# A change to a kernel

A Trainium2 kernel in Tile. Each change is traced through the code before it is run; then its result is given, and at the end why.

## The inputs

From the reference program:

~~~python
D_MODEL = 1024
BATCH = 1
SEQ = 512
DEPTH = 2
N_HEADS = 16
HEAD_DIM = 64
ATTN_WIDTH = N_HEADS * HEAD_DIM
DILATED_PATTERNS = ((128, 1), (512, 4), (2048, 16))
N_GROUPS = len(DILATED_PATTERNS)
FOX_Q_BLOCK = 128
ROT_DIM = HEAD_DIM // 4
ROPE_THETA = 500000.0
D_FF = -(-8 * D_MODEL // (3 * 256)) * 256
RMS_EPS = 1e-6
NEG_INF = -1e30
N_MIXERS = 2
N_A_LAYERS = (DEPTH + 1) // 2
N_B_LAYERS = DEPTH // 2
N_LRU = (DEPTH + 1) // 2
N_RET = DEPTH // 2
D_RNN = 3 * D_MODEL // 2
N_GATE_BLOCKS = 16
BLOCK_W = D_RNN // N_GATE_BLOCKS
CONV_W = 4
C_RG = 8.0
RET_HEADS = D_MODEL // 256
QK_HEAD = 256
V_HEAD = 2 * QK_HEAD
QK_DIM = RET_HEADS * QK_HEAD
V_DIM = RET_HEADS * V_HEAD
CHUNK = 128
ROPE_BASE = 10000.0
GN_EPS = 1e-5
_drawn_inputs = setup_inputs
def setup_inputs(seed=0):
    out = dict(first_inputs(seed))
    for name, value in second_inputs(seed + 1).items():
        if name != "x":
            out[name + "_2"] = value
    return out
def setup_inputs(seed=0):
    import zlib
    import numpy as np
    out = dict(_drawn_inputs(seed))
    spreads = {}
    factors = {'a_norm': 3.685, 'b_norm': 3.298, 'lru_b_a_2': 8.0, 'lru_b_x_2': 7.492}
    for name, (base, spread) in spreads.items():
        noise = np.random.default_rng([zlib.crc32(name.encode()), seed]).standard_normal(out[name].shape)
        drawn = base * np.exp(spread * noise) if base else spread * noise
        out[name] = __import__('jax').numpy.asarray(drawn.astype(out[name].dtype))
    for name, factor in factors.items():
        out[name] = (out[name] * factor).astype(out[name].dtype)
    return out
~~~

## The kernel

This version passes the check below. Parts that the changes do not touch are left out, as marked.

~~~python
import math
from contextlib import ExitStack, contextmanager
import numpy as np
import concourse.bass as bass
import concourse.tile as tile
from concourse import bass_isa, mybir
from concourse._compat import with_exitstack
F32 = mybir.dt.float32
F32R = mybir.dt.float32r
AF = mybir.ActivationFunctionType
ALU = mybir.AluOpType
RED = bass_isa.ReduceOp
P = 128
S = 512
HALF = S // 2
D = 1024
KC = D // P
NPAIR = 8
NF = 22
DFF = NF * P
DRNN = 1536
NCH = DRNN // P
RMS_EPS = 1e-6
GN_EPS = 1e-5
NEG = -1e30
UNIT = 1024
_PAR = {}
# ... lines 28 to 35 left out
NPAR = _npar
_CST = {}
# ... lines 38 to 44 left out
NCST = _ncst
NKEEP = 384
NUNITS = 352 + 12 + 16 + 8
PSB = {"mm": 3, "sc": 2, "pv": 2, "sm": 1}
CYCLE = ("mm", "sc", "pv", "mm", "sc", "pv", "mm")
@with_exitstack
def block_kernel(ctx: ExitStack, tc: tile.TileContext, xT, wall, par_d, cst_d, outT, rec):
    nc = tc.nc
    V, A, G, T = nc.vector, nc.scalar, nc.gpsimd, nc.tensor
    keep = ctx.enter_context(tc.tile_pool(name="keep", bufs=1))
    hp = ctx.enter_context(tc.tile_pool(name="hp", bufs=1))
    wp = ctx.enter_context(tc.tile_pool(name="wp", bufs=3))
    small = ctx.enter_context(tc.tile_pool(name="small", bufs=6))
    pp = ctx.enter_context(tc.tile_pool(name="pp", bufs=1, space=bass.MemoryType.PSUM))
    uid = [0]
    where = {}
    def nm(s):
        uid[0] += 1
        return f"{s}{uid[0]}"
    @contextmanager
    def room(name, **tags):
        with tc.tile_pool(name=name, bufs=1) as pool:
            was = {t: where.get(t) for t in tags}
            for t, n in tags.items():
                where[t] = (pool, n)
            yield
            where.update(was)
    def gen(tag, dt=F32, cols=S):
        pool, n = where[tag]
        return pool.tile([P, cols], dt, tag=tag, name=nm(tag), bufs=n)
    ctx.enter_context(room("base", x=16, t=5, c=4, n=4))
    turn = [0]
    def psum(tag="mm"):
        if tag == "any":
            turn[0] += 1
            tag = CYCLE[turn[0] % len(CYCLE)]
        return pp.tile([P, S], F32, tag=tag, name=nm("ps"), bufs=PSB[tag])
    def sm(n):
        return small.tile([P, n], F32, tag=f"sm{n}", name=nm("sm"))
    def f32(t):
        return t.bitcast(F32)
    units = {}
    wpos = [0]
    def issue(u):
        if u in units or u >= NUNITS:
            return
        raw = wp.tile([P, UNIT], F32, tag="wr", name=nm("wr"), bufs=2)
        hi = wp.tile([P, UNIT], F32R, tag="wh", name=nm("wh"))
        nc.sync.dma_start(raw, wall[u])
        A.copy(hi, raw)
        lo = wp.tile([P, UNIT], F32R, tag="wl", name=nm("wl"))
        V.tensor_tensor(lo, raw, f32(hi), ALU.subtract)
        units[u] = (hi, lo)
    def wget(spec, width=P):
        a = wpos[0]
        wpos[0] += width
        u, c = a // UNIT, a % UNIT
        assert c + width <= UNIT
        rec.append((a, width, spec))
        issue(u)
        issue(u + 1)
        hi, lo = units[u]
        return hi[:, c : c + width], lo[:, c : c + width]
    def wblk(name, k, c0, width=P):
        return wget((name, k * P, c0), width)
    def mm3(o, w, x, start, stop):
        T.matmul(o, w[0], x[0], start=start, stop=False)
        T.matmul(o, w[0], x[1], start=False, stop=False)
        T.matmul(o, w[1], x[0], start=False, stop=stop)
    def proj(name, c0, xs, tag="any", o=None, tok=None):
        first = o is None
        if first:
            o = psum(tag)
        n = len(xs)
        for k in range(n):
            w = wblk(name, k, c0)
            if tok is None:
                mm3(o, w, xs[k], k == 0, k == n - 1)
            else:
                ts_ = slice(tok * HALF, (tok + 1) * HALF)
                mm3(o[:, ts_], w, [x[:, ts_] for x in xs[k]], k == 0 and first, k == n - 1 and not first)
        return o
    cst = keep.tile([P, NKEEP], F32, tag="cst", name="cst")
    par = keep.tile([P, NPAR], F32, tag="par", name="par")
    def C(name):
        o, n = _CST[name]
        return cst[:, o : o + n]
    def pcol(name, i):
        o, _ = _PAR[name]
        return par[:, o + i : o + i + 1]
    ident, ones = C("ident"), C("ones")
    h = [hp.tile([P, S], F32, tag=f"h{k}", name=f"h{k}") for k in range(KC)]
# ... lines 137 to 140 left out
    nc.gpsimd.dma_start(cst, cst_d[:, :NKEEP])
    def load_const(name, i=0, tag="c"):
        o, _ = _CST[name]
        t = gen(tag)
        nc.gpsimd.dma_start(t, cst_d[:, o + i * S : o + (i + 1) * S])
        return t
    def split(src, gcol, tag):
        hi = gen(tag, F32R)
        lo = gen(tag, F32R)
        split_to((hi, lo), src, gcol)
        return hi, lo
    def split_to(parts, src, gcol, sl=slice(None)):
        hi, lo, src = parts[0][:, sl], parts[1][:, sl], src[:, sl]
        if gcol is None:
            A.copy(hi, src)
            V.tensor_tensor(lo, src, f32(hi), ALU.subtract)
        else:
            A.activation(hi, src, AF.Copy, scale=gcol)
            V.scalar_tensor_tensor(lo, src, gcol, f32(hi), ALU.mult, ALU.subtract)
    class SumSq:
        def __init__(self, n=S):
            self.acc, self.n = None, n
        def add(self, src, scale=None):
            sq = gen("n")[:, : self.n]
            if scale is None:
                A.activation(sq, src, AF.Square)
            else:
                A.activation(sq, src, AF.Square, scale=scale)
            if self.acc is None:
                self.acc = sq
            else:
                G.tensor_tensor(self.acc, self.acc, sq, ALU.add)
    def colsums(accs, perm=False):
        o = psum("sm")
        ls = [a[:, t * P : (t + 1) * P] for a in accs for t in range(a.shape[1] // P)]
        if perm:
            v = accs[0].rearrange("p (l c) -> p c l", c=4)
            ls += [v[:, c, :] for c in range(4)]
        for t, l in enumerate(ls):
            T.matmul(o[:, t : t + 1], l, ones[:, 0:1], start=(t == 0), stop=(t == len(ls) - 1), skip_group_check=True)
        return o[:, : len(ls)]
    def rsqrt_cols(v, n):
        s = sm(8)[:, :n]
        A.sqrt(s, v)
        r = sm(8)[:, :n]
        V.reciprocal(r, s)
        t = sm(8)[:, :n]
        V.tensor_tensor(t, r, r, ALU.mult)
        V.tensor_tensor(t, t, v, ALU.mult)
        V.tensor_scalar(t, t, -0.5, 1.5, ALU.mult, ALU.add)
        r2 = small.tile([P, 8], F32, tag="rc", name=nm("rc"))[:, :n]
        V.tensor_tensor(r2, r, t, ALU.mult)
        return r2
    def bcast(rc, rb):
        n = rb.shape[1] // P
        dg = gen("n")
        for t in range(n):
            V.tensor_scalar(dg[:, t * P : (t + 1) * P], ident, rc[:, t : t + 1], None, ALU.mult)
        o = psum("sm")
        T.matmul(o[:, : n * P], ones, dg[:, : n * P], start=True, stop=True)
        A.copy(rb, o[:, : n * P])
        return rb
    def make_r(acc, n, eps, perm=False, rb=None, tag="c"):
        o = colsums([acc], perm)
        m = o.shape[1]
        v = sm(8)[:, :m]
        V.tensor_scalar(v, o, 1.0 / n, eps, ALU.mult, ALU.add)
        rc = rsqrt_cols(v, m)
        if rb is None:
            rb = gen(tag)
        return bcast(rc, rb), rc
    xs = []
    ss = SumSq()
    for k in range(KC):
        xs.append(split(h[k], pcol("a_norm", k), "x"))
        ss.add(h[k])
    rb, rc = make_r(ss.acc, D, RMS_EPS, perm=True)
    rotc, rots = load_const("rotc"), load_const("rots")
    V.tensor_tensor(rotc, rotc, rb, ALU.mult)
    V.tensor_tensor(rots, rots, rb, ALU.mult)
    shuf = [8 + i for i in range(8)] + list(range(8)) + list(range(16, 32))
    def pv_(t):
        return t.rearrange("p (l c) -> p c l", c=4)
    def cv_(t):
        return t.rearrange("p (c l) -> p c l", c=4)
    def rot_evac(o, permuted):
        a, b = gen("t"), gen("t")
        V.tensor_tensor(a, o, rotc, ALU.mult)
        V.stream_shuffle(b, o, shuf)
        G.tensor_tensor(b, b, rots, ALU.mult)
        q = gen("q")
        if permuted:
            V.tensor_tensor(cv_(q), pv_(a), pv_(b), ALU.add)
        else:
            V.tensor_tensor(q, a, b, ALU.add)
        return q
    def v_tile(tag, n, ws, order, rcol):
        vt = gen(tag, cols=4 * n * 192)
        v4 = vt.rearrange("p (t q x) -> p t q x", t=4, x=192)
        for t in range(4):
            G.memset(v4[:, t, :, 64:128], 1.0)
        po = [psum(), psum()]
        for k in range(KC):
            w = wget((ws, k), 256)
            for t in range(4):
                l = [(pv_(x)[:, t, :] if order else x[:, t * P : (t + 1) * P]) for x in xs[k]]
                mm3(po[t // 2][:, (t % 2) * 256 : (t % 2 + 1) * 256], l, w, k == 0 and t % 2 == 0, k == KC - 1 and t % 2 == 1)
        for t in range(4):
            src = po[t // 2][:, (t % 2) * 256 : (t % 2 + 1) * 256].rearrange("p (q e d) -> p q e d", q=n, e=2)
            dst = v4[:, t].rearrange("p q (e d) -> p q e d", e=3)[:, :, 0:3:2, :]
            A.activation(dst, src, AF.Copy, scale=rcol(t))
        return v4
    def finish(pvps):
        rd, ov = gen("u"), gen("u")
        A.copy(rd[0:64], pvps[0][64:128])
        A.copy(rd[64:128], pvps[1][0:64])
        V.reciprocal(rd, rd)
        V.tensor_tensor(ov[0:64], pvps[0][0:64], rd[0:64], ALU.mult)
        V.tensor_tensor(ov[64:128], pvps[1][64:128], rd[64:128], ALU.mult)
        return ov
    def resid(m, o, gname, ss, xs):
        V.tensor_tensor(h[m], o, h[m], ALU.add)
        if xs is not None:
            xs.append(split(h[m], pcol(gname, m), "x"))
            ss.add(h[m])
    def out_part(name, ys, k0, k1, gname=None, ss=None, xs=None):
        for m in range(KC):
            o = psum()
            for k in range(k0, k1):
                mm3(o, wblk(name, k, m * P), ys[k], k == k0, k == k1 - 1)
            resid(m, o, gname, ss, xs)
    room1 = room("p1", o=10, q=12, v0=2, v1=2, s=2, u=5, mk=1)
    room1.__enter__()
    mk = gen("mk", cols=640)
    mo_ = _CST["mask0"][0]
    nc.gpsimd.dma_start(mk, cst_d[:, mo_ : mo_ + 640])
    mask0, mask1, mask2 = mk[:, :384], mk[:, 384:512], mk[:, 512:640]
    ovT = []
    v0 = None
    W4 = (64, 64, 64, 32)
    for p in range(NPAIR):
        qk = []
        for g in (1, 2, 0):
            q = rot_evac(proj("a_w_in", g * 3072 + p * P, xs, "mm"), True)
            k = rot_evac(proj("a_w_in", g * 3072 + 1024 + p * P, xs, "mm"), g > 0)
            qk.append((q, k))
        qk = [qk[2], qk[0], qk[1]]
        ps_ = []
        for hh in range(2):
            r = slice(64 * hh, 64 * hh + 64)
            s = gen("s", cols=1920)
            s1, s2, sa, sb = s[:, 0:512], s[:, 512:1024], s[:, 1024:1536], s[:, 1536:1920]
            for g, dst, mk in ((1, s1, mask1), (2, s2, mask2)):
                o = psum("sc")
                q, k = qk[g]
                for c in range(4):
                    cs = slice(c * P, (c + 1) * P)
# ... lines 298 to 322 left out
            sv = s[:, 0:1024].rearrange("p (g x) -> p g x", g=2)
            V.tensor_tensor(sv, sv, mb.unsqueeze(1).to_broadcast([P, 2, S]), ALU.subtract)
            mbv = cv_(mb)
            for j in range(4):
                V.tensor_tensor(sj[j], sj[j], mbv[:, :, 32 * j : 32 * j + W4[j]], ALU.subtract)
            A.activation(s[:, :1920], s[:, :1920], AF.Exp)
            ps_.append((s1, s2, sj))
        v1 = v_tile("v1", 2, ("v12", p), True, lambda t: rc[:, 4 + t : 5 + t])
        if p % 2 == 0:
            v0 = v_tile("v0", 2, ("v0", p), False, lambda t: rc[:, t : t + 1])
        pvps = []
        for hh in range(2):
            s1, s2, sj = ps_[hh]
            vs_ = slice(64 * hh, 64 * hh + 128)
            pvp = psum("pv")
            for g, src in ((1, s1), (2, s2)):
                for c in range(4):
                    cs = slice(c * P, (c + 1) * P)
                    T.matmul(pvp[:, cs], v1[:, c, g - 1, vs_], src[:, cs], start=(g == 1 and c == 0), stop=False, skip_group_check=True)
            pvv = cv_(pvp)
            for j in range(4):
                T.matmul(pvv[:, :, 32 * j : 32 * j + W4[j]], v0[:, j, p % 2, vs_], sj[j], start=False, stop=(j == 3), skip_group_check=True)
            pvps.append(pvp)
        ov = finish(pvps)
        hi, lo = gen("o", F32R), gen("o", F32R)
        A.copy(pv_(hi), cv_(ov))
        V.tensor_tensor(pv_(lo), cv_(ov), pv_(f32(hi)), ALU.subtract)
        ovT.append((hi, lo))
        if p == 4:
            out_part("a_w_out", ovT, 0, 4)
    out_part("a_w_out", ovT, 4, 6)
    ss0, nxs = SumSq(), []
    out_part("a_w_out", ovT, 6, 8, "ffn0", ss0, nxs)
    xs = nxs
    room1.__exit__(None, None, None)
    def ffn(i, ss, xs, after):
        rb, _ = make_r(ss.acc, D, RMS_EPS)
        with room(f"f{i}", a=28):
            for half in range(2):
                act = []
                for f in range(half * 11, half * 11 + 11):
                    og = proj(f"gu{i}", f * P, xs)
                    gs = gen("t")
                    V.tensor_tensor(gs, og, rb, ALU.mult)
                    A.activation(gs, gs, AF.Silu)
                    ou = proj(f"gu{i}", DFF + f * P, xs)
                    us = gen("t")
                    V.tensor_tensor(us, ou, rb, ALU.mult)
                    V.tensor_tensor(us, us, gs, ALU.mult)
                    act.append(split(us, None, "a"))
                for m in range(KC):
                    o = psum("any")
                    for k in range(11):
                        mm3(o, wblk(f"down{i}", half * 11 + k, m * P), act[k], k == 0, k == 10)
                    V.tensor_tensor(h[m], o, h[m], ALU.add)
                    if half == 1:
                        after(m)
    ss, nxs = SumSq(), []
    def after0(m):
        nxs.append(split(h[m], pcol("b_norm", m), "x"))
        ss.add(h[m])
    ffn(0, ss0, xs, after0)
    xs = nxs
    rb, rc = make_r(ss.acc, D, RMS_EPS)
    rb8 = gen("c")
    V.tensor_scalar(rb8, rb, 0.125, None, ALU.mult)
    zps = psum("sc")
    wz = wget(("z",), P)
    wpos[0] += UNIT - P
    for k in range(KC):
        cs = slice(16 * k, 16 * k + 16)
        mm3(zps[:16, :], [w[:, cs] for w in wz], xs[k], k == 0, k == KC - 1)
    z16 = gen("t")[:16]
    A.copy(z16, zps[:16])
    zt = psum("sc")
    for t in range(4):
        T.transpose(zt[:, 16 * t : 16 * t + 16], z16[:, t * P : (t + 1) * P], ident[:16, :16])
    z = sm(64)
    b_f = par[:, _PAR["b_f"][0] : _PAR["b_f"][0] + 16]
    for t in range(4):
        cs = slice(16 * t, 16 * t + 16)
        V.scalar_tensor_tensor(z[:, cs], zt[:, cs], rc[:, t : t + 1], b_f, ALU.mult, ALU.add)
    def log1p_exp_negabs(z, u, w, t):
# ... lines 406 to 420 left out
    V.tensor_tensor(nlf, nlf, z, ALU.subtract)
    cps = psum("sc")
    for t in range(4):
        cs = slice(16 * t, 16 * t + 16)
        for u in range(t + 1):
            T.matmul(cps[:, cs], C("tri") if u == t else ones, nlf[:, 16 * u : 16 * u + 16], start=(t == 0 and u == 0),
                     stop=(t == 3 and u == 3), skip_group_check=True)
    ncol = keep.tile([P, 64], F32, tag="ncol", name="ncol")
    V.tensor_copy(ncol, cps[:, :64])
    room2 = room("p2", o=12, q=8, v0=2, s=3, u=6, fm=1)
    room2.__enter__()
    foxmask = load_const("foxmask", tag="fm")
    ovT = []
    JO = (0, 512, 896, 1152, 1280)
    for p in range(NPAIR):
        q, k = gen("q"), gen("q")
        V.tensor_tensor(q, proj("b_w_in", p * P, xs, "mm"), rb8, ALU.mult)
        V.tensor_tensor(k, proj("b_w_in", 1024 + p * P, xs, "mm"), rb, ALU.mult)
        ps_ = []
        for hh in range(2):
            r = slice(64 * hh, 64 * hh + 64)
            hd = 2 * p + hh
            s = gen("s", cols=1280)
            sj = [s[:, JO[j] : JO[j + 1]] for j in range(4)]
# ... lines 445 to 460 left out
            for j in range(4):
                V.tensor_tensor(sj[j], sj[j], mb[:, j * P :], ALU.subtract)
            A.activation(s, s, AF.Exp)
            ps_.append(sj)
        if p % 2 == 0:
            v0 = v_tile("v0", 2, ("vb", p), False, lambda t: rc[:, t : t + 1])
        pvps = []
        for hh in range(2):
            sj = ps_[hh]
            pvp = psum("pv")
            for j in range(4):
                T.matmul(pvp[:, j * P :], v0[:, j, p % 2, 64 * hh : 64 * hh + 128], sj[j], start=(j == 0), stop=(j == 3), skip_group_check=True)
            pvps.append(pvp)
        ovT.append(split(finish(pvps), None, "o"))
        if p == 5:
            out_part("b_w_out", ovT, 0, 5)
    out_part("b_w_out", ovT, 5, 6)
    ss1, nxs = SumSq(), []
    out_part("b_w_out", ovT, 6, 8, "ffn1", ss1, nxs)
    xs = nxs
    room2.__exit__(None, None, None)
    fin = keep.tile([P, 16], F32, tag="fin", name="fin")
    gF, gF0 = fin[:, 0:8], fin[:, 8:16]
    o1, o2 = _PAR["final"][0], _PAR["pre0"][0]
    V.tensor_copy(gF, par[:, o1 : o1 + 8])
    V.tensor_tensor(gF0, par[:, o1 : o1 + 8], par[:, o2 : o2 + 8], ALU.mult)
    ss, ss2, nxs = SumSq(), SumSq(), []
    def after1(m):
        nxs.append(split(h[m], gF0[:, m : m + 1], "x"))
        ss.add(h[m])
        ss2.add(h[m], gF[:, m : m + 1])
    ffn(1, ss1, xs, after1)
    xs = nxs
    co = colsums([ss.acc, ss2.acc])
    v = sm(8)
    V.tensor_scalar(v, co[:, :8], 1.0 / D, None, ALU.mult)
    v1 = sm(8)[:, :4]
    V.tensor_scalar(v1, v[:, :4], RMS_EPS, None, ALU.add)
    r1 = rsqrt_cols(v1, 4)
    v2 = sm(8)[:, :4]
    V.tensor_tensor(v2, r1, r1, ALU.mult)
    V.tensor_tensor(v2, v2, v[:, 4:8], ALU.mult)
    V.tensor_scalar(v2, v2, RMS_EPS, None, ALU.add)
    r2 = rsqrt_cols(v2, 4)
    V.tensor_tensor(r2, r2, r1, ALU.mult)
    r12 = bcast(r2, gen("c"))
    r1b = bcast(r1, gen("c"))
    for m in range(KC):
        V.scalar_tensor_tensor(h[m], h[m], gF[:, m : m + 1], r1b, ALU.mult, ALU.mult)
    lo_ = _PAR["lam"][0]
    lam = par[:, lo_ : lo_ + 12]
    c8 = keep.tile([P, 12], F32, tag="c8", name="c8")
    nc8 = keep.tile([P, 12], F32, tag="nc8", name="nc8")
# ... lines 514 to 518 left out
    V.tensor_scalar(nc8, c8, -1.0, None, ALU.mult)
    xb = [None] * NCH
    xsp = [None] * NCH
    hs = [None] * NCH
    def lru_x(j):
        o = proj("lru_in", j * P, xs)
        t = gen("t")
        V.tensor_tensor(t, o, r12, ALU.mult)
        y = gen("y")
        V.tensor_scalar(y, t, pcol("conv_w", 36 + j), pcol("conv_b", j), ALU.mult, ALU.add)
        for i in (1, 2, 3):
            V.scalar_tensor_tensor(y[:, i:], t[:, : S - i], pcol("conv_w", (3 - i) * 12 + j), y[:, i:], ALU.mult, ALU.add)
        xb[j] = y
        xsp[j] = split(y, None, "xs")
    WIN = ((0, 1), (0, 1, 2), (1, 2))
    def lru_gates(q):
        rs, is_ = [], []
        for g, bias in (("wa", "b_a"), ("wx", "b_x")):
            for a in range(3):
                o = psum("any")
                for n, b in enumerate(WIN[a]):
                    mm3(o, wget((g, 3 * q + b, 3 * q + a)), xsp[3 * q + b], n == 0, n == len(WIN[a]) - 1)
                t = gen("ri")
                A.activation(t, o, AF.Sigmoid, bias=pcol(bias, 3 * q + a))
                (rs if g == "wa" else is_).append(t)
        for a in range(3):
            j = 3 * q + a
            V.tensor_tensor(is_[a], is_[a], xb[j], ALU.mult)
        als, ths = [], []
        for a in range(3):
            j = 3 * q + a
            al, th = gen("ri"), gen("ri")
            A.activation(al, rs[a], AF.Exp, scale=nc8[:, j : j + 1])
            A.activation(th, rs[a], AF.Tanh, scale=c8[:, j : j + 1])
            a2 = rs[a]
            A.activation(a2, al, AF.Square)
            V.scalar_tensor_tensor(th, a2, 1.0, th, ALU.add, ALU.mult)
            als.append(al)
            ths.append(th)
        for a in range(3):
            A.sqrt(ths[a], ths[a])
        for a in range(3):
            V.tensor_tensor(ths[a], ths[a], is_[a], ALU.mult)
            t = gen("hs")
            V.tensor_tensor_scan(t, als[a], ths[a], 0.0, ALU.mult, ALU.add)
            hs[3 * q + a] = t
    room3 = room("p3", hs=12)
    room3.__enter__()
    with room("p3a", y=7, xs=12, ri=14):
        for q in range(5):
            if q < 4:
                for j in range(3 * q, 3 * q + 3):
                    lru_x(j)
            if q > 0:
                lru_gates(q - 1)
    room3b = room("p3b", ys=24, os=8)
    room3b.__enter__()
    ys = []
    for j in range(NCH):
        o = proj("lru_in", DRNN + j * P, xs)
        t = gen("t")
        V.tensor_tensor(t, o, r12, ALU.mult)
        A.activation(t, t, AF.Silu)
        V.tensor_tensor(t, t, hs[j], ALU.mult)
        ys.append(split(t, None, "ys"))
    def post_proj(name, ys, tag, tok, os):
        ss = SumSq(HALF)
        ts_ = slice(tok * HALF, (tok + 1) * HALF)
        for m in range(KC):
            o = psum("any")
            n = len(ys)
            for k in range(n):
                mm3(o[:, :HALF], wblk(name, k, m * P), [y[:, ts_] for y in ys[k]], k == 0, k == n - 1)
            if tok == 0:
                os.append(gen(tag))
            A.copy(os[m][:, ts_], o[:, :HALF])
            ss.add(os[m][:, ts_])
        rb = gen("n")[:, :HALF]
        make_r(ss.acc, D, RMS_EPS, rb=rb)
        return rb
    os, xs = [], []
    rb, rcs = gen("c"), []
    for tok in range(2):
        ts_ = slice(tok * HALF, (tok + 1) * HALF)
        rp = post_proj("lru_out", ys, "os", tok, os)
        ss = SumSq(HALF)
        for m in range(KC):
            V.scalar_tensor_tensor(os[m][:, ts_], os[m][:, ts_], pcol("post0", m), rp, ALU.mult, ALU.mult)
            V.tensor_tensor(h[m][:, ts_], h[m][:, ts_], os[m][:, ts_], ALU.add)
            if tok == 0:
                xs.append((gen("x", F32R), gen("x", F32R)))
            split_to(xs[m], h[m], pcol("pre1", m), ts_)
            ss.add(h[m][:, ts_])
        _, rc = make_r(ss.acc, D, RMS_EPS, rb=rb[:, ts_])
        rcs += [rc[:, 0:1], rc[:, 1:2]]
    room3b.__exit__(None, None, None)
    room3.__exit__(None, None, None)
    cosr, sinr = load_const("cos"), load_const("sin")
    V.tensor_tensor(cosr, cosr, rb, ALU.mult)
    V.tensor_tensor(sinr, sinr, rb, ALU.mult)
    def rot_half(o1, o2):
        a, b = gen("t"), gen("t")
        V.tensor_tensor(a, o1, cosr, ALU.mult)
        V.tensor_tensor(b, o1, sinr, ALU.mult)
        c, d = gen("t"), gen("t")
        V.tensor_tensor(c, o2, sinr, ALU.mult)
        V.tensor_tensor(d, o2, cosr, ALU.mult)
        G.tensor_tensor(a, a, c, ALU.subtract)
        G.tensor_tensor(d, d, b, ALU.add)
        return split(a, None, "q"), split(d, None, "q")
    def v_part(hd, vps, ts_):
        for kk in range(KC):
            w = wblk("ret_in", kk, 2048 + hd * 512, 512)
            for t in ts_:
                l = [x[:, t * P : (t + 1) * P] for x in xs[kk]]
                mm3(vps[t], l, w, kk == 0, kk == KC - 1)
    room4 = room("p4", y1=16)
    room4.__enter__()
    room4a = room("p4a", q=11, v=9, sc=8, dec=1)
    room4a.__enter__()
    y1 = []
    for hd in range(4):
        cq = (hd * 256, hd * 256 + P, 1024 + hd * 256, 1024 + hd * 256 + P)
        vps = [None] * 4
        if hd == 0:
            vps[0], vps[1] = psum("pv"), psum("pv")
            v_part(hd, vps, (0, 1))
            qo = [psum(x) for x in ("mm", "mm", "mm", "sc")]
            for tok in range(2):
                for i, c in enumerate(cq):
                    for k in range(KC):
                        sl = slice(tok * HALF, (tok + 1) * HALF)
                        mm3(qo[i][:, sl], wblk("ret_in", k, c), [x[:, sl] for x in xs[k]], k == 0 and tok == 0, k == KC - 1 and tok == 1)
            qs, ks = rot_half(qo[0], qo[1]), rot_half(qo[2], qo[3])
            vps[2], vps[3] = psum("mm"), psum("sc")
            v_part(hd, vps, (2, 3))
        else:
            qs = rot_half(proj("ret_in", cq[0], xs, "mm"), proj("ret_in", cq[1], xs, "mm"))
            ks = rot_half(proj("ret_in", cq[2], xs, "mm"), proj("ret_in", cq[3], xs, "mm"))
            vps = [psum(x) for x in ("mm", "mm", "mm", "sc")]
            v_part(hd, vps, range(4))
        vs = [split(vps[t], rcs[t], "v") for t in range(4)]
        dec = load_const("decay", hd, "dec")
        sc = []
        for j in range(4):
            n = S - P * j
            o = psum("sc")
            for c in range(2):
                mm3(o[:, :n], [x[:, j * P : (j + 1) * P] for x in ks[c]], [x[:, j * P :] for x in qs[c]], c == 0, c == 1)
            t = gen("t")
            V.tensor_tensor(t[:, :n], o[:, :n], dec[:, :n], ALU.mult)
            hi, lo = gen("sc", F32R), gen("sc", F32R)
            A.copy(hi[:, :n], t[:, :n])
            V.tensor_tensor(lo[:, :n], t[:, :n], f32(hi)[:, :n], ALU.subtract)
            sc.append((hi[:, :n], lo[:, :n]))
        os = []
        for e in range(4):
            o = psum("pv")
            for j in range(4):
                mm3(o[:, j * P :], [x[:, e * P : (e + 1) * P] for x in vs[j]], sc[j], j == 0, j == 3)
            t = gen("y1")
            A.copy(t, o)
            os.append(t)
        acc = gen("n")
        G.tensor_tensor(acc, os[0], os[1], ALU.add)
        G.tensor_tensor(acc, acc, os[2], ALU.add)
        V.tensor_tensor(acc, acc, os[3], ALU.add)
        mo = psum("sm")
        T.matmul(mo, ones, acc, start=True, stop=True)
        ss = SumSq()
        for e in range(4):
            V.scalar_tensor_tensor(os[e], mo, -1.0 / 512, os[e], ALU.mult, ALU.add)
            ss.add(os[e])
        gb, _ = make_r(ss.acc, 512, GN_EPS, tag="n")
        for e in range(4):
            V.tensor_tensor(os[e], os[e], gb, ALU.mult)
            y1.append(os[e])
    room4a.__exit__(None, None, None)
    room4b = room("p4b", ys=32)
    room4b.__enter__()
    ys = []
    for i in range(16):
        o = proj("ret_in", 4096 + i * P, xs)
        t = gen("t")
        V.tensor_tensor(t, o, rb, ALU.mult)
        A.activation(t, t, AF.Silu)
        V.tensor_tensor(t, t, y1[i], ALU.mult)
        ys.append(split(t, None, "ys"))
    os = []
    for tok in range(2):
        ts_ = slice(tok * HALF, (tok + 1) * HALF)
        rp = post_proj("ret_out", ys, "y1", tok, os)
        for m in range(KC):
            V.scalar_tensor_tensor(os[m][:, ts_], os[m][:, ts_], pcol("post1", m), rp, ALU.mult, ALU.mult)
            V.tensor_tensor(os[m][:, ts_], os[m][:, ts_], h[m][:, ts_], ALU.add)
            (nc.sync if m % 2 else nc.scalar).dma_start(outT[m * P : (m + 1) * P, ts_], os[m][:, ts_])
    room4b.__exit__(None, None, None)
    room4.__exit__(None, None, None)
    assert (wpos[0] + UNIT - 1) // UNIT == NUNITS, wpos[0] / UNIT
def _constants():
    f = np.float32
    out = np.zeros((P, NCST), f)
    def put(name, a):
        o, n = _CST[name]
        out[:, o : o + n] = a
# ... lines 724 to 741 left out
    rc, rs = np.ones((64, S), f), np.zeros((64, S), f)
# ... lines 743 to 752 left out
    dec = []
    for hd in range(4):
# ... lines 755 to 773 left out
        elif spec[0] in ("wa", "wx"):
# ... lines 775 to 790 left out
def _pack_params(i):
    out = np.zeros((P, NPAR), np.float32)
    def put(name, v):
        o, n = _PAR[name]
        out[:, o : o + n] = np.asarray(v).reshape(n, P).T
# ... lines 796 to 811 left out
def kernel(**inputs):
# ... lines 813 to 815 left out
    W = {
# ... lines 817 to 825 left out
    def din(name, shape):
        return nc.dram_tensor(name, shape, F32, kind="ExternalInput").ap()
# ... lines 828 to 831 left out
    outT = nc.dram_tensor("out_0_dram", (D, S), F32, kind="ExternalOutput").ap()
# ... lines 833 to 845 left out
~~~

## The check

Each version is built for the chip and then run in the instruction-level simulator with its race detector on. The run must end, and the outputs must be finite and agree with the reference within bounds. A version can fail by a data race, a semaphore race, a deadlock, NaN or inf, wrong values, a read of memory that it has not written, or a refusal by the build. The simulator fills memory that was never written with NaN and refuses most reads of bytes that still belong to an earlier tile. Tile gives a tile its slot at its first write; tiles of one tag take their slots in the order in which the code first writes them, while other ready work may be reordered; a deadlock over slots is found when the kernel is built. The race detector takes semaphore waits and drains, with what follows from them, as order. Queue order serves between TensorE's matmuls and transposes, except in the row-tile case below; on another engine it does not order a compute instruction's write after an earlier compute instruction's read, whatever the distance. It also counts as data races, when nothing orders them, two engines on one PSUM bank and 32-partition quadrant, reads included; two matmuls from different row tiles of one tiling mode into one bank and quadrant; and two Pool instructions in which different Q7 cores both read or both write the same 16 partitions, the cores being counted from each operand's start partition. A wait on an engine's compute instruction covers its earlier compute instructions. Most reads of SBUF or PSUM bytes last written under another tensor's name are refused, padding included.

## Change 1, to the kernel above

~~~diff
--- before.py
+++ after.py
@@ -103,6 +103,7 @@
         rec.append((a, width, spec))
         issue(u)
         issue(u + 1)
+        issue(u + 2)
         hi, lo = units[u]
         return hi[:, c : c + width], lo[:, c : c + width]
     def wblk(name, k, c0, width=P):
@@ -200,24 +201,30 @@
         T.matmul(o[:, : n * P], ones, dg[:, : n * P], start=True, stop=True)
         A.copy(rb, o[:, : n * P])
         return rb
-    def make_r(acc, n, eps, perm=False, rb=None, tag="c"):
-        o = colsums([acc], perm)
-        m = o.shape[1]
-        v = sm(8)[:, :m]
-        V.tensor_scalar(v, o, 1.0 / n, eps, ALU.mult, ALU.add)
-        rc = rsqrt_cols(v, m)
-        if rb is None:
-            rb = gen(tag)
-        return bcast(rc, rb), rc
+    class Factor:
+        def __init__(self, acc, n, eps, perm=False, rb=None, tag="c"):
+            self.args = acc, n, eps, perm
+            self.rb, self.tag = rb, tag
+        def one(self):
+            acc, n, eps, perm = self.args
+            o = colsums([acc], perm)
+            m = o.shape[1]
+            v = sm(8)[:, :m]
+            V.tensor_scalar(v, o, 1.0 / n, eps, ALU.mult, ALU.add)
+            self.rc = rsqrt_cols(v, m)
+            return self
+        def two(self):
+            if self.rb is None:
+                self.rb = gen(self.tag)
+            bcast(self.rc, self.rb)
+            return self
     xs = []
     ss = SumSq()
     for k in range(KC):
         xs.append(split(h[k], pcol("a_norm", k), "x"))
         ss.add(h[k])
-    rb, rc = make_r(ss.acc, D, RMS_EPS, perm=True)
+    fac = Factor(ss.acc, D, RMS_EPS, perm=True)
     rotc, rots = load_const("rotc"), load_const("rots")
-    V.tensor_tensor(rotc, rotc, rb, ALU.mult)
-    V.tensor_tensor(rots, rots, rb, ALU.mult)
     shuf = [8 + i for i in range(8)] + list(range(8)) + list(range(16, 32))
     def pv_(t):
         return t.rearrange("p (l c) -> p c l", c=4)
@@ -269,7 +276,7 @@
             for k in range(k0, k1):
                 mm3(o, wblk(name, k, m * P), ys[k], k == k0, k == k1 - 1)
             resid(m, o, gname, ss, xs)
-    room1 = room("p1", o=10, q=12, v0=2, v1=2, s=2, u=5, mk=1)
+    room1 = room("p1", o=12, q=10, v0=2, v1=2, s=2, u=5, mk=1)
     room1.__enter__()
     mk = gen("mk", cols=640)
     mo_ = _CST["mask0"][0]
@@ -278,13 +285,20 @@
     ovT = []
     v0 = None
     W4 = (64, 64, 64, 32)
-    for p in range(NPAIR):
-        qk = []
+    def qk_proj(p):
+        out = {}
         for g in (1, 2, 0):
-            q = rot_evac(proj("a_w_in", g * 3072 + p * P, xs, "mm"), True)
-            k = rot_evac(proj("a_w_in", g * 3072 + 1024 + p * P, xs, "mm"), g > 0)
-            qk.append((q, k))
-        qk = [qk[2], qk[0], qk[1]]
+            q = proj("a_w_in", g * 3072 + p * P, xs, "mm")
+            if p == 0 and g == 1:
+                fac.one()
+            k = proj("a_w_in", g * 3072 + 1024 + p * P, xs, "mm")
+            if p == 0 and g == 1:
+                fac.two()
+                V.tensor_tensor(rotc, rotc, fac.rb, ALU.mult)
+                V.tensor_tensor(rots, rots, fac.rb, ALU.mult)
+            out[g] = rot_evac(q, True), rot_evac(k, g > 0)
+        return out
+    def scores(qk):
         ps_ = []
         for hh in range(2):
             r = slice(64 * hh, 64 * hh + 64)
@@ -327,9 +341,8 @@
                 V.tensor_tensor(sj[j], sj[j], mbv[:, :, 32 * j : 32 * j + W4[j]], ALU.subtract)
             A.activation(s[:, :1920], s[:, :1920], AF.Exp)
             ps_.append((s1, s2, sj))
-        v1 = v_tile("v1", 2, ("v12", p), True, lambda t: rc[:, 4 + t : 5 + t])
-        if p % 2 == 0:
-            v0 = v_tile("v0", 2, ("v0", p), False, lambda t: rc[:, t : t + 1])
+        return ps_
+    def weigh(p, ps_, v0, v1):
         pvps = []
         for hh in range(2):
             s1, s2, sj = ps_[hh]
@@ -348,25 +361,39 @@
         A.copy(pv_(hi), cv_(ov))
         V.tensor_tensor(pv_(lo), cv_(ov), pv_(f32(hi)), ALU.subtract)
         ovT.append((hi, lo))
-        if p == 4:
+    todo = None
+    for p in range(NPAIR):
+        qk = qk_proj(p)
+        if todo:
+            weigh(*todo)
+        if p == 5:
             out_part("a_w_out", ovT, 0, 4)
+        ps_ = scores(qk)
+        v1 = v_tile("v1", 2, ("v12", p), True, lambda t: fac.rc[:, 4 + t : 5 + t])
+        if p % 2 == 0:
+            v0 = v_tile("v0", 2, ("v0", p), False, lambda t: fac.rc[:, t : t + 1])
+        todo = p, ps_, v0, v1
     out_part("a_w_out", ovT, 4, 6)
+    weigh(*todo)
     ss0, nxs = SumSq(), []
     out_part("a_w_out", ovT, 6, 8, "ffn0", ss0, nxs)
     xs = nxs
     room1.__exit__(None, None, None)
     def ffn(i, ss, xs, after):
-        rb, _ = make_r(ss.acc, D, RMS_EPS)
+        fac = Factor(ss.acc, D, RMS_EPS)
         with room(f"f{i}", a=28):
             for half in range(2):
                 act = []
                 for f in range(half * 11, half * 11 + 11):
                     og = proj(f"gu{i}", f * P, xs)
-                    gs = gen("t")
+                    if f == 0:
+                        fac.one()
+                    ou = proj(f"gu{i}", DFF + f * P, xs)
+                    if f == 0:
+                        rb = fac.two().rb
+                    gs, us = gen("t"), gen("t")
                     V.tensor_tensor(gs, og, rb, ALU.mult)
                     A.activation(gs, gs, AF.Silu)
-                    ou = proj(f"gu{i}", DFF + f * P, xs)
-                    us = gen("t")
                     V.tensor_tensor(us, ou, rb, ALU.mult)
                     V.tensor_tensor(us, us, gs, ALU.mult)
                     act.append(split(us, None, "a"))
@@ -383,15 +410,15 @@
         ss.add(h[m])
     ffn(0, ss0, xs, after0)
     xs = nxs
-    rb, rc = make_r(ss.acc, D, RMS_EPS)
-    rb8 = gen("c")
-    V.tensor_scalar(rb8, rb, 0.125, None, ALU.mult)
     zps = psum("sc")
     wz = wget(("z",), P)
     wpos[0] += UNIT - P
     for k in range(KC):
         cs = slice(16 * k, 16 * k + 16)
         mm3(zps[:16, :], [w[:, cs] for w in wz], xs[k], k == 0, k == KC - 1)
+    qk0 = proj("b_w_in", 0, xs, "mm"), proj("b_w_in", 1024, xs, "mm")
+    fac = Factor(ss.acc, D, RMS_EPS).one()
+    rc = fac.rc
     z16 = gen("t")[:16]
     A.copy(z16, zps[:16])
     zt = psum("sc")
@@ -427,15 +454,21 @@
                      stop=(t == 3 and u == 3), skip_group_check=True)
     ncol = keep.tile([P, 64], F32, tag="ncol", name="ncol")
     V.tensor_copy(ncol, cps[:, :64])
-    room2 = room("p2", o=12, q=8, v0=2, s=3, u=6, fm=1)
+    rb = fac.two().rb
+    rb8 = gen("c")
+    V.tensor_scalar(rb8, rb, 0.125, None, ALU.mult)
+    room2 = room("p2", o=12, q=5, v0=2, s=6, u=6, fm=1)
     room2.__enter__()
     foxmask = load_const("foxmask", tag="fm")
     ovT = []
     JO = (0, 512, 896, 1152, 1280)
-    for p in range(NPAIR):
+    def fox_qk(p):
+        qo, ko = qk0 if p == 0 else (proj("b_w_in", p * P, xs, "mm"), proj("b_w_in", 1024 + p * P, xs, "mm"))
         q, k = gen("q"), gen("q")
-        V.tensor_tensor(q, proj("b_w_in", p * P, xs, "mm"), rb8, ALU.mult)
-        V.tensor_tensor(k, proj("b_w_in", 1024 + p * P, xs, "mm"), rb, ALU.mult)
+        V.tensor_tensor(q, qo, rb8, ALU.mult)
+        V.tensor_tensor(k, ko, rb, ALU.mult)
+        return q, k
+    def fox_scores(p, q, k):
         ps_ = []
         for hh in range(2):
             r = slice(64 * hh, 64 * hh + 64)
@@ -462,8 +495,8 @@
                 V.tensor_tensor(sj[j], sj[j], mb[:, j * P :], ALU.subtract)
             A.activation(s, s, AF.Exp)
             ps_.append(sj)
-        if p % 2 == 0:
-            v0 = v_tile("v0", 2, ("vb", p), False, lambda t: rc[:, t : t + 1])
+        return ps_
+    def fox_weigh(p, ps_, v0):
         pvps = []
         for hh in range(2):
             sj = ps_[hh]
@@ -472,9 +505,20 @@
                 T.matmul(pvp[:, j * P :], v0[:, j, p % 2, 64 * hh : 64 * hh + 128], sj[j], start=(j == 0), stop=(j == 3), skip_group_check=True)
             pvps.append(pvp)
         ovT.append(split(finish(pvps), None, "o"))
-        if p == 5:
-            out_part("b_w_out", ovT, 0, 5)
-    out_part("b_w_out", ovT, 5, 6)
+    todo = []
+    for p in range(NPAIR):
+        qk = fox_qk(p)
+        if len(todo) == 2:
+            fox_weigh(*todo.pop(0))
+        if p == 7:
+            out_part("b_w_out", ovT, 0, 4)
+        ps_ = fox_scores(p, *qk)
+        if p % 2 == 0:
+            v0 = v_tile("v0", 2, ("vb", p), False, lambda t: rc[:, t : t + 1])
+        todo.append((p, ps_, v0))
+    fox_weigh(*todo[0])
+    out_part("b_w_out", ovT, 4, 6)
+    fox_weigh(*todo[1])
     ss1, nxs = SumSq(), []
     out_part("b_w_out", ovT, 6, 8, "ffn1", ss1, nxs)
     xs = nxs
@@ -491,6 +535,7 @@
         ss2.add(h[m], gF[:, m : m + 1])
     ffn(1, ss1, xs, after1)
     xs = nxs
+    lru_o = [proj("lru_in", 0, xs)]
     co = colsums([ss.acc, ss2.acc])
     v = sm(8)
     V.tensor_scalar(v, co[:, :8], 1.0 / D, None, ALU.mult)
@@ -503,6 +548,7 @@
     V.tensor_scalar(v2, v2, RMS_EPS, None, ALU.add)
     r2 = rsqrt_cols(v2, 4)
     V.tensor_tensor(r2, r2, r1, ALU.mult)
+    lru_o.append(proj("lru_in", P, xs))
     r12 = bcast(r2, gen("c"))
     r1b = bcast(r1, gen("c"))
     for m in range(KC):
@@ -521,7 +567,7 @@
     xsp = [None] * NCH
     hs = [None] * NCH
     def lru_x(j):
-        o = proj("lru_in", j * P, xs)
+        o = lru_o[j] if j < 2 else proj("lru_in", j * P, xs)
         t = gen("t")
         V.tensor_tensor(t, o, r12, ALU.mult)
         y = gen("y")
@@ -543,7 +589,7 @@
                 (rs if g == "wa" else is_).append(t)
         for a in range(3):
             j = 3 * q + a
-            V.tensor_tensor(is_[a], is_[a], xb[j], ALU.mult)
+            G.tensor_tensor(is_[a], is_[a], xb[j], ALU.mult)
         als, ths = [], []
         for a in range(3):
             j = 3 * q + a
@@ -564,14 +610,14 @@
             hs[3 * q + a] = t
     room3 = room("p3", hs=12)
     room3.__enter__()
-    with room("p3a", y=7, xs=12, ri=14):
+    with room("p3a", y=6, xs=12, ri=12):
         for q in range(5):
             if q < 4:
                 for j in range(3 * q, 3 * q + 3):
                     lru_x(j)
             if q > 0:
                 lru_gates(q - 1)
-    room3b = room("p3b", ys=24, os=8)
+    room3b = room("p3b", ys=24)
     room3b.__enter__()
     ys = []
     for j in range(NCH):
@@ -579,43 +625,49 @@
         t = gen("t")
         V.tensor_tensor(t, o, r12, ALU.mult)
         A.activation(t, t, AF.Silu)
-        V.tensor_tensor(t, t, hs[j], ALU.mult)
+        G.tensor_tensor(t, t, hs[j], ALU.mult)
         ys.append(split(t, None, "ys"))
-    def post_proj(name, ys, tag, tok, os):
+    def post_proj(name, ys, tok, new, mid):
         ss = SumSq(HALF)
         ts_ = slice(tok * HALF, (tok + 1) * HALF)
+        os = []
         for m in range(KC):
+            if m == 2:
+                mid()
             o = psum("any")
             n = len(ys)
             for k in range(n):
                 mm3(o[:, :HALF], wblk(name, k, m * P), [y[:, ts_] for y in ys[k]], k == 0, k == n - 1)
-            if tok == 0:
-                os.append(gen(tag))
-            A.copy(os[m][:, ts_], o[:, :HALF])
-            ss.add(os[m][:, ts_])
-        rb = gen("n")[:, :HALF]
-        make_r(ss.acc, D, RMS_EPS, rb=rb)
-        return rb
-    os, xs = [], []
+            os.append(new())
+            A.copy(os[m], o[:, :HALF])
+            ss.add(os[m])
+        return os, Factor(ss.acc, D, RMS_EPS, rb=gen("n")[:, :HALF])
+    xs = []
     rb, rcs = gen("c"), []
-    for tok in range(2):
+    def lru_resid(tok, os, fac):
         ts_ = slice(tok * HALF, (tok + 1) * HALF)
-        rp = post_proj("lru_out", ys, "os", tok, os)
+        rp = fac.one().two().rb
         ss = SumSq(HALF)
         for m in range(KC):
-            V.scalar_tensor_tensor(os[m][:, ts_], os[m][:, ts_], pcol("post0", m), rp, ALU.mult, ALU.mult)
-            V.tensor_tensor(h[m][:, ts_], h[m][:, ts_], os[m][:, ts_], ALU.add)
+            V.scalar_tensor_tensor(os[m], os[m], pcol("post0", m), rp, ALU.mult, ALU.mult)
+            V.tensor_tensor(h[m][:, ts_], h[m][:, ts_], os[m], ALU.add)
             if tok == 0:
                 xs.append((gen("x", F32R), gen("x", F32R)))
             split_to(xs[m], h[m], pcol("pre1", m), ts_)
             ss.add(h[m][:, ts_])
-        _, rc = make_r(ss.acc, D, RMS_EPS, rb=rb[:, ts_])
-        rcs += [rc[:, 0:1], rc[:, 1:2]]
+        f = Factor(ss.acc, D, RMS_EPS, rb=rb[:, ts_]).one().two()
+        rcs.extend([f.rc[:, 0:1], f.rc[:, 1:2]])
+    pair = []
+    def new_os():
+        if not pair:
+            t = gen("t")
+            pair.extend((t[:, :HALF], t[:, HALF:]))
+        return pair.pop(0)
+    first = post_proj("lru_out", ys, 0, new_os, lambda: None)
+    second = post_proj("lru_out", ys, 1, new_os, lambda: lru_resid(0, *first))
     room3b.__exit__(None, None, None)
     room3.__exit__(None, None, None)
     cosr, sinr = load_const("cos"), load_const("sin")
-    V.tensor_tensor(cosr, cosr, rb, ALU.mult)
-    V.tensor_tensor(sinr, sinr, rb, ALU.mult)
     def rot_half(o1, o2):
         a, b = gen("t"), gen("t")
         V.tensor_tensor(a, o1, cosr, ALU.mult)
@@ -637,28 +689,28 @@
     room4a = room("p4a", q=11, v=9, sc=8, dec=1)
     room4a.__enter__()
     y1 = []
-    for hd in range(4):
+    vs, dec = [None] * 4, None
+    def ret_v(hd, vps, ts_):
+        v_part(hd, vps, ts_)
+        for t in ts_:
+            vs[t] = split(vps[t], rcs[t], "v")
+    def ret_qk(hd):
         cq = (hd * 256, hd * 256 + P, 1024 + hd * 256, 1024 + hd * 256 + P)
-        vps = [None] * 4
-        if hd == 0:
-            vps[0], vps[1] = psum("pv"), psum("pv")
-            v_part(hd, vps, (0, 1))
-            qo = [psum(x) for x in ("mm", "mm", "mm", "sc")]
-            for tok in range(2):
-                for i, c in enumerate(cq):
-                    for k in range(KC):
-                        sl = slice(tok * HALF, (tok + 1) * HALF)
-                        mm3(qo[i][:, sl], wblk("ret_in", k, c), [x[:, sl] for x in xs[k]], k == 0 and tok == 0, k == KC - 1 and tok == 1)
-            qs, ks = rot_half(qo[0], qo[1]), rot_half(qo[2], qo[3])
-            vps[2], vps[3] = psum("mm"), psum("sc")
-            v_part(hd, vps, (2, 3))
-        else:
-            qs = rot_half(proj("ret_in", cq[0], xs, "mm"), proj("ret_in", cq[1], xs, "mm"))
-            ks = rot_half(proj("ret_in", cq[2], xs, "mm"), proj("ret_in", cq[3], xs, "mm"))
-            vps = [psum(x) for x in ("mm", "mm", "mm", "sc")]
-            v_part(hd, vps, range(4))
-        vs = [split(vps[t], rcs[t], "v") for t in range(4)]
-        dec = load_const("decay", hd, "dec")
+        if hd > 0:
+            q = rot_half(proj("ret_in", cq[0], xs, "mm"), proj("ret_in", cq[1], xs, "mm"))
+            return q, rot_half(proj("ret_in", cq[2], xs, "mm"), proj("ret_in", cq[3], xs, "mm"))
+        ret_v(0, [psum("pv"), psum("pv")], (0, 1))
+        lru_resid(1, *second)
+        V.tensor_tensor(cosr, cosr, rb, ALU.mult)
+        V.tensor_tensor(sinr, sinr, rb, ALU.mult)
+        qo = [psum(x) for x in ("mm", "mm", "mm", "sc")]
+        for tok in range(2):
+            sl = slice(tok * HALF, (tok + 1) * HALF)
+            for i, c in enumerate(cq):
+                for k in range(KC):
+                    mm3(qo[i][:, sl], wblk("ret_in", k, c), [x[:, sl] for x in xs[k]], k == 0 and tok == 0, k == KC - 1 and tok == 1)
+        return rot_half(qo[0], qo[1]), rot_half(qo[2], qo[3])
+    def ret_scores(qs, ks, dec):
         sc = []
         for j in range(4):
             n = S - P * j
@@ -667,10 +719,11 @@
                 mm3(o[:, :n], [x[:, j * P : (j + 1) * P] for x in ks[c]], [x[:, j * P :] for x in qs[c]], c == 0, c == 1)
             t = gen("t")
             V.tensor_tensor(t[:, :n], o[:, :n], dec[:, :n], ALU.mult)
-            hi, lo = gen("sc", F32R), gen("sc", F32R)
-            A.copy(hi[:, :n], t[:, :n])
-            V.tensor_tensor(lo[:, :n], t[:, :n], f32(hi)[:, :n], ALU.subtract)
-            sc.append((hi[:, :n], lo[:, :n]))
+            parts = gen("sc", F32R), gen("sc", F32R)
+            split_to(parts, t, None, slice(0, n))
+            sc.append([x[:, :n] for x in parts])
+        return sc
+    def ret_out(sc):
         os = []
         for e in range(4):
             o = psum("pv")
@@ -681,37 +734,71 @@
             os.append(t)
         acc = gen("n")
         G.tensor_tensor(acc, os[0], os[1], ALU.add)
-        G.tensor_tensor(acc, acc, os[2], ALU.add)
+        V.tensor_tensor(acc, acc, os[2], ALU.add)
         V.tensor_tensor(acc, acc, os[3], ALU.add)
+        return os, acc
+    def ret_mean(os, acc):
         mo = psum("sm")
         T.matmul(mo, ones, acc, start=True, stop=True)
         ss = SumSq()
         for e in range(4):
             V.scalar_tensor_tensor(os[e], mo, -1.0 / 512, os[e], ALU.mult, ALU.add)
             ss.add(os[e])
-        gb, _ = make_r(ss.acc, 512, GN_EPS, tag="n")
+        return Factor(ss.acc, 512, GN_EPS, tag="n")
+    def ret_norm(os, f):
+        gb = f.two().rb
         for e in range(4):
             V.tensor_tensor(os[e], os[e], gb, ALU.mult)
-            y1.append(os[e])
+        y1.extend(os)
+    sc = None
+    for hd in range(5):
+        if hd < 4:
+            qs, ks = ret_qk(hd)
+            dec = load_const("decay", hd, "dec")
+        if hd > 0:
+            os, acc = ret_out(sc)
+        if hd < 4:
+            if hd == 0:
+                ret_v(0, [None, None, psum("mm"), psum("sc")], (2, 3))
+            else:
+                vps = [psum(x) for x in ("mm", "mm", "mm", "sc")]
+                v_part(hd, vps, range(4))
+                f = ret_mean(os, acc)
+                for t in range(4):
+                    vs[t] = split(vps[t], rcs[t], "v")
+                f.one()
+            sc = ret_scores(qs, ks, dec)
+            if hd > 0:
+                ret_norm(os, f)
     room4a.__exit__(None, None, None)
     room4b = room("p4b", ys=32)
     room4b.__enter__()
+    f = None
     ys = []
     for i in range(16):
         o = proj("ret_in", 4096 + i * P, xs)
+        if i == 0:
+            f = ret_mean(os, acc)
+        elif i == 1:
+            f.one()
+        elif i == 2:
+            ret_norm(os, f)
         t = gen("t")
         V.tensor_tensor(t, o, rb, ALU.mult)
         A.activation(t, t, AF.Silu)
-        V.tensor_tensor(t, t, y1[i], ALU.mult)
+        G.tensor_tensor(t, t, y1[i], ALU.mult)
         ys.append(split(t, None, "ys"))
-    os = []
-    for tok in range(2):
+    def put(tok, os, fac):
         ts_ = slice(tok * HALF, (tok + 1) * HALF)
-        rp = post_proj("ret_out", ys, "y1", tok, os)
+        rp = fac.one().two().rb
         for m in range(KC):
-            V.scalar_tensor_tensor(os[m][:, ts_], os[m][:, ts_], pcol("post1", m), rp, ALU.mult, ALU.mult)
-            V.tensor_tensor(os[m][:, ts_], os[m][:, ts_], h[m][:, ts_], ALU.add)
-            (nc.sync if m % 2 else nc.scalar).dma_start(outT[m * P : (m + 1) * P, ts_], os[m][:, ts_])
+            V.scalar_tensor_tensor(os[m], os[m], pcol("post1", m), rp, ALU.mult, ALU.mult)
+            V.tensor_tensor(os[m], os[m], h[m][:, ts_], ALU.add)
+            (nc.sync if m % 2 else nc.scalar).dma_start(outT[m * P : (m + 1) * P, ts_], os[m])
+    new_os = lambda: gen("y1")[:, :HALF]
+    first = post_proj("ret_out", ys, 0, new_os, lambda: None)
+    second = post_proj("ret_out", ys, 1, new_os, lambda: put(0, *first))
+    put(1, *second)
     room4b.__exit__(None, None, None)
     room4.__exit__(None, None, None)
     assert (wpos[0] + UNIT - 1) // UNIT == NUNITS, wpos[0] / UNIT
~~~

### Trace

1. Hunks in order.
   - `wget`: adds `issue(u + 2)`; tags wr (2), wh (3), wl (3).
   - `make_r` becomes `Factor.one`/`two`; PSUM tag sm, tags n, c, rc, sm8.
   - Phase a: o 10→12, q 12→10; `qk_proj`, `scores`, `weigh`, with weighing one pair late.
   - `ffn`: factor steps sit between two projections.
   - Phase b: `qk0` held in PSUM mm; q 8→5, s 3→6; weighing two pairs late.
   - LRU: `lru_o` held in PSUM; y 7→6, ri 14→12, os dropped; two products move to Pool.
   - `post_proj`/`lru_resid`: half tiles from tag t, residual run inside the second pass.
   - Retention: `ret_*` pipelined over five trips; output halves in y1.

2. Does `issue(u + 2)` want a fourth wh slot? At the first `wget` of unit u, units u, u+1, u+2 need three slots. The holder of the third is u-1. Each caller emits its `mm3` right after its `wget`, so every matmul on u-1 is already in the code. wr has two slots, and raw u is freed by `V.tensor_tensor(lo, raw, f32(hi), ...)`, emitted inside its own `issue`. All waits point backward.

3. Do reordered weights straddle a unit or change the total? `proj` is 8·128 = 1024, one unit; v_tile 8·256 is two; `v_part` 8·512 is four; `out_part` with four, two, two k is 4+2+2 units, against 5+1+2 before in phase b. Gates take 14·128 per q, 7168 over four. Totals and alignment are kept; `rec` follows the new order. `_pack_stream` is left out.

4. Phase a, first trip. q is in mm, `fac.one()` makes rc from `ss.acc` through sm, k takes a second mm, `fac.two()` writes rb, then rotc and rots are scaled, and only then does `rot_evac` read them. Tag c holds rotc, rots, rb: 3 of 4. Tag n holds acc, then dg.
   For p=1: six q tiles are written; p=0's six were last read in `scores(0)`, so 10 slots serve. `weigh(0)` precedes `scores(1)`, freeing both s slots, and v1 likewise. At p=5 `weigh(4)` makes five pairs, 10 o tiles, then `out_part(0,4)` frees four. At the end `out_part(4,6)` has pairs 4 to 6, then `weigh(7)`. The keys of `out` are g, matching `qk[g]`. `mk` becomes local to `scores`, while mask1 and mask2 are bound outside. Some score lines are left out; no printed name is missing.

5. `ffn`: og and ou hold two of the "any" banks while the factor uses sm. rb is bound at f=0 of half 0, before its first read; it is local and persists to half 1. t holds gs and us. Closed.

6. Phase b: can `qk0` starve anyone? It holds 2 of 3 mm; zps, zt and cps use sc, and factors use sm. `fox_qk(0)` reads it before `v_tile` asks for two mm. rc exists before `z` reads it; rb and rb8 exist before `fox_qk(0)`.
   For slots: at p=2 `weigh(0)` runs before `scores(2)`, so s holds 4 of 6. v0 at p=4 needs the p=0 tile gone; `weigh(1)` ran at p=3. At p=7 `weigh(5)` makes exactly six pairs, 12 of 12 o slots, then `out_part(0,4)` frees eight before `weigh(6)`. The margin is zero but sufficient.

7. Space in room2: o 24, q 10, v0 12, s 30, u 12, fm 2 = 90 KiB. Room4+4b holds 96 KiB beside the same base pools, in the version that passes, and is unchanged. Room1's o+q stays 22. The other rooms do not grow.

8. LRU: `lru_o[0]` and `[1]` take consecutive CYCLE tags, at worst two mm; both are read in `lru_x(0)` and `lru_x(1)`. At q=1, y holds xb 0..2 and 3..5: 6 of 6; `lru_gates(0)` frees three before q=2. ri in one gate call: three rs, three is_, six al/th = 12 of 12, and the next call comes after all are consumed. The Pool products have SBUF operands on 128 partitions from 0, and the Trainium skill bars Pool from PSUM.

9. Do half tiles overrun t=5? `first` takes eight halves, 4 tiles. In `second`, m=0 takes the fifth and m=1 its other half. At m==2, `mid()` runs `lru_resid(0, *first)`, which uses no t and frees four; m=2 then gets a slot. `second` ends with 4 held. `rot_half` needs 4 more, but `lru_resid(1, *second)` comes before it in `ret_qk(0)`.
   Tag n inside `mid()`: second's acc, rb, the residual acc and one sq: 4 of 4. The first acc was freed by `one()`, dg by the broadcast matmul, and each further sq follows the Pool add that frees the last. The `rb` slot is taken at its copy, after dg's write. Closed.

10. Are unwritten x columns read? `ret_v(0, ..., (0, 1))` reads columns 0..255 and rcs[0], rcs[1], written at tok 0. `lru_resid(1)` fills 256..511 before the q/k and t=2,3 readers, and before the `cosr`/`sinr` scaling with the full rb. Old xs were last read by the ys loop. The os, n, x and h tiles survive room3's exit since they are in base or hp.

11. Retention, hd=1: `ret_qk` writes eight q after `ret_scores(0)` read the old eight. `ret_out(sc)` reads old vs and sc before new splits (8 of 9 v) and new scores (8 of 8 sc). vps takes three mm and one sc, freed by splits before `ret_scores`. mo and the column sums take sm in turn. At hd=4 only `ret_out` runs; its os are in room4 and acc in base, so room4a's exit is harmless.

12. Last block: y1 has 12 entries at i=0, extended to 16 at i==2, before y1[12]. The output halves take 8 and 8 of 16 y1 slots after the products; each `put` reads the halves written, and bcast sees two 128-column blocks.

13. Cross-engine orders come from Tile's tracked dependencies, and no new manual synchronisation or PSUM sharing appears. The riskiest change is tag t across the two LRU passes, closed by `lru_resid(0, *first)` at `m == 2` and `lru_resid(1, *second)` before `rot_half`; tags o, y, ri and n sit at exact capacity without exceeding it. No fault was found, so the forecast is a pass, with residual doubt from the omitted lines.

Verdict before the run: it passes the check (chance of passing: 84 in 100).

### Result

The version passed the check.

## Why change 1 passed

A near version read memory that it had not written, or went out of bounds:

~~~text
RuntimeError: Attempt to read data for sbuf tensor c2144_12895 (id: 1693) accessed memory that's potentially conflicting with
  - c1123_7170 (line 74, id: 893)
~~~

From that version to this one:

~~~diff
--- before.py
+++ after.py
@@ -669,6 +669,4 @@
     room3.__exit__(None, None, None)
     cosr, sinr = load_const("cos"), load_const("sin")
-    V.tensor_tensor(cosr, cosr, rb, ALU.mult)
-    V.tensor_tensor(sinr, sinr, rb, ALU.mult)
     def rot_half(o1, o2):
         a, b = gen("t"), gen("t")
@@ -704,4 +702,6 @@
         ret_v(0, [psum("pv"), psum("pv")], (0, 1))
         lru_resid(1, *second)
+        V.tensor_tensor(cosr, cosr, rb, ALU.mult)
+        V.tensor_tensor(sinr, sinr, rb, ALU.mult)
         qo = [psum(x) for x in ("mm", "mm", "mm", "sc")]
         for tok in range(2):
~~~

The place where the near version broke is the delayed second residual. `rb` is one "c" tile filled in halves: `lru_resid(0, *first)` writes columns 0 to 255 through `rb=rb[:, ts_]`, and columns 256 to 511 get a value under that name only in `lru_resid(1, *second)`. That call now runs inside `ret_qk(0)`, after `ret_v(0, ..., (0, 1))`. `V.tensor_tensor(cosr, cosr, rb, ALU.mult)` and its `sinr` twin read all 512 columns. They stand after `lru_resid(1, *second)` and before `rot_half`, so every byte of `rb` is written by then.

The near version had the two products directly after the `load_const` calls, ahead of that write. Its message refuses a read of `c2144_12895` over bytes of `c1123_7170`, both "c" tiles. The message names no instruction, but the moved lines read only three "c" tiles, and `load_const` fills `cosr` and `sinr` whole; so `c2144_12895` is `rb`, whose right half still held an earlier tile of its slot. The two moved lines are the whole difference between the versions.

The rule, from the check's text and the message: most reads of SBUF or PSUM bytes last written under another tensor's name are refused. In the kernel before the change both halves were filled in the `for tok in range(2)` loop before the scaling.

The trace in hindsight. Step 10 decided the case: `lru_resid(1)` fills 256..511 "before the `cosr`/`sinr` scaling with the full rb". The sums recount: room2 is 24+10+12+30+12+2 = 90 KiB, y is 6 of 6, ri 12 of 12, and t is 5 at its peak.

Step 13 ranks tag t as riskiest, while the near version shows the write order of `rb` to be the place that broke. One count is missing: tag rc has six slots. From the tok 0 residual's second factor, whose rc goes into `rcs`, to hd=3 exactly six are written, and the seventh, at i=1, follows the last read of `rcs`.

The pass settles the doubt about the left-out score lines and stream packing for this check; chip behaviour is not run.

To carry over. When a tile filled in halves has its second half's producer moved later, find every full-width read of that tile and check that it still comes after both writes.
